# A change to a kernel

A Trainium2 kernel in raw Bass. Each change is traced through the code before it is run; then its result is given, and at the end why.

## The inputs

From the reference program:

~~~python
D_MODEL = 1024
BATCH = 1
SEQ = 512
DEPTH = 2
CHUNK = 64
N_META = 16
Q_BLOCK = 128
N_MIXERS = 3
NEG_INF = -1e30
REL_BUCKETS = 32
REL_MAX_DIST = 128
REL_HEADS = 16
D_FF = 2816
A_HEADS = 8
A_HD = 64
A_VD = 2 * A_HD
B_HEADS = 16
B_Q_RANK = 256
B_KV_RANK = 256
B_VD = 64
IDX_HEADS = 8
IDX_DIM = 64
TOPK_MAX = 256
C_Q_HEADS = 16
C_KV_HEADS = 2
C_GROUP = C_Q_HEADS // C_KV_HEADS
C_HD = 64
WINDOW = 128
WINDOW_CHUNKS = -(-WINDOW // CHUNK)
C_BEHIND = WINDOW_CHUNKS * CHUNK
DEPTH_2 = 1
HEAD_DIM = 64
ATTN_PATTERNS = ((128, 1), (512, 4), (2048, 16))
N_PATTERNS = 3
HEADS_PER_PATTERN = 4
N_ATTN_HEADS = N_PATTERNS * HEADS_PER_PATTERN
ATTN_WIDTH = N_ATTN_HEADS * HEAD_DIM
ATTN_OUT_WIDTH = HEADS_PER_PATTERN * HEAD_DIM
N_KEYS = ATTN_PATTERNS[0][0] // ATTN_PATTERNS[0][1] + 1
REL_MAX_DIST_2 = 2048
SSM_GROUP = 16
SSM_STATE = 64
SSM_WIDTH = 512
SSM_GROUPS = SSM_WIDTH // SSM_GROUP
DT_MIN = 1e-3
DT_MAX = 1e-1
MEM_LEN = 256
XATTN_HEADS = 4
XATTN_HEAD_DIM = 128
def setup_inputs(seed=0):
    out = dict(first_inputs(seed))
    for name, value in second_inputs(seed + 1).items():
        if name != "x":
            out[name + "_2"] = value
    return out
def setup_inputs(seed=0):
    import zlib
    import numpy as np
    out = dict(_drawn_inputs(seed))
    spreads = {}
    factors = {'a_lambda': 3.415,
     'b_q_norm': 8.0,
     'ffn1_norm_2': 8.0,
     'mix_norm_2': 8.0,
     'ssm_a_re_2': 64.0,
     'ssm_a_im_2': 35.472,
     'ssm_log_dt_2': 41.12,
     'ssm_b_re_2': 52.808,
     'ssm_b_im_2': 50.616,
     'ssm_c_re_2': 51.896,
     'ssm_c_im_2': 50.04,
     'mem_norm_2': 8.0,
     'ffn2_norm_2': 24.288,
     'final_norm_2': 7.944,
     'rel_table_2': 3.618}
    for name, (base, spread) in spreads.items():
        noise = np.random.default_rng([zlib.crc32(name.encode()), seed]).standard_normal(out[name].shape)
        drawn = base * np.exp(spread * noise) if base else spread * noise
        out[name] = __import__('jax').numpy.asarray(drawn.astype(out[name].dtype))
    for name, factor in factors.items():
        out[name] = (out[name] * factor).astype(out[name].dtype)
    return out
~~~

## The kernel

This version passes the check below. Parts that the changes do not touch are left out, as marked.

~~~python
import math
from contextlib import ExitStack
import numpy as np
import concourse.bass as bass
from concourse import mybir
F32 = mybir.dt.float32
F32R = mybir.dt.float32r
I32 = mybir.dt.int32
ALU = mybir.AluOpType
ACT = mybir.ActivationFunctionType
AX = mybir.AxisListType
P = 128
D = 1024
KC = D // P
META = 16
SEQ = 512
TOK = META + SEQ
# ... lines 18 to 29 left out
MEM = 256
# ... lines 31 to 41 left out
def split_tokens(n):
    return [(0, n)] if n <= 512 else [(0, n // 2), (n // 2, n // 2)]
def folded(ap, n):
    return ap.rearrange("p (a c) -> p a c", a=len(split_tokens(n)))
def build(nc, x_t, meta_t, mem_t, bias_onehot, dil_onehot, rel_bias, dil_table, gains, wi, wo, w_out,
# ... lines 47 to 49 left out
    with top:
        def sb(ctx, name, shape, dt=F32):
            return ctx.enter_context(nc.sbuf_tensor(name, shape, dt))
        retired = []
        def sems(ctx, names):
            got = [ctx.enter_context(nc.semaphore(n)) for n in names.split()]
            with nc.Block() as block:
                @block.gpsimd
                def _(pool):
                    for s in retired:
                        pool.sem_clear(s)
                    for s in got:
                        pool.sem_inc(s, 1)
            retired.clear()
            ctx.callback(retired.extend, got)
            return got
        acc = top.enter_context(nc.psum_tensor("acc", [P, 8, 512], F32))
# ... lines 67 to 80 left out
        gate_dram = nc.dram_tensor("gate_scratch", (3 * KC, P, SEQ), F32, kind="Internal").ap()
        GATES_HELD = 4
        gates_stored = [top.enter_context(nc.semaphore(f"gates_stored{n}")) for n in range(GATES_HELD)]
        with ExitStack() as st:
# ... lines 85 to 94 left out
            with nc.Block() as block:
                @block.sync
                def _(sp):
                    sp.dma_start(table[:, :], rel_bias).then_inc(loaded, 16)
                    sp.dma_start(onehot[:, :], bias_onehot).then_inc(loaded, 16)
                    sp.dma_start(d_table[0:BUCKETS, :], dil_table).then_inc(loaded, 16)
                    sp.dma_start(d_onehot[:, :], dil_onehot).then_inc(loaded, 16)
                    sp.dma_start(h[:, :, META:TOK], x_t).then_inc(moved, 16)
                    sp.dma_start(h[:, :, 0:META], meta_t).then_inc(moved, 16)
                    sp.dma_start(gain[:, :, :], gains).then_inc(moved, 16)
                    sp.wait_ge(vec_ev, 1 + len(cuts_b) + len(cuts_d))
                    sp.dma_start(bias_dram, bias_v[:, :]).then_inc(vec_stored, 16)
                    sp.dma_start(dil_dram, dil_v[:, :]).then_inc(vec_stored, 16)
                    sp.wait_ge(moved, 49)
                    sp.wait_ge(vec_stored, 32)
                @block.gpsimd
                def _(pool):
                    pool.memset(ones[:, :], 1.0)
                    pool.memset(eps_t[:, :], EPS)
                    pool.memset(ident[:, :], 0.0).then_inc(zeroed, 1)
                    pool.wait_ge(zeroed, 2)
                    pool.affine_select(out=ident[:, :], in_=ident[:, :], compare_op=ALU.not_equal, fill=1.0,
                                       base=0, pattern=[[-1, P]], channel_multiplier=1)
                @block.vector
                def _(dve):
                    dve.memset(ones64[:, :], 0.0)
                    dve.drain()
                    dve.memset(ones64[0:64, 0:64], 1.0)
                    dve.memset(ones64[64:P, 64:P], 1.0)
                    dve.memset(d_table[BUCKETS:BUCKETS + 1, :], MASKED).then_inc(filled, 1)
                    for n, (a, w) in enumerate(cuts_b):
                        dve.wait_ge(vec_mm, 1 + n + 1)
                        dve.tensor_copy(bias_v[:, a:a + w], acc[0:HEADS, n, 0:w]).then_inc(vec_ev, 1)
                    for n, (a, w) in enumerate(cuts_d):
                        dve.wait_ge(vec_mm, 1 + len(cuts_b) + n + 1)
                        dve.tensor_copy(dil_v[:, a:a + w], acc[0:12, len(cuts_b) + n, 0:w]).then_inc(vec_ev, 1)
                @block.tensor
                def _(pe):
                    pe.wait_ge(loaded, 65)
                    pe.wait_ge(filled, 2)
                    for n, (a, w) in enumerate(cuts_b):
                        pe.matmul(acc[0:HEADS, n, 0:w], table[:, :], onehot[:, a:a + w],
                                  start=True, stop=True).then_inc(vec_mm, 1)
                    for n, (a, w) in enumerate(cuts_d):
                        pe.matmul(acc[0:12, len(cuts_b) + n, 0:w], d_table[:, :], d_onehot[:, a:a + w],
                                  start=True, stop=True).then_inc(vec_mm, 1)
        def norm_stage(g, tag, src, at, n, dst, chunks=KC):
            with ExitStack() as st:
# ... lines 143 to 147 left out
                pieces = split_tokens(n)
# ... lines 149 to 151 left out
                    def _(act):
                        for c in range(chunks):
                            if c >= 2:
                                act.wait_ge(summed, 1 + c - 1)
                            act.activation(sq[:, c % 2, :], src[:, c, at:at + n], ACT.Square).then_inc(squared, 1)
                        act.wait_ge(summed, 1 + chunks)
                        act.activation(folded(std[:, :], n), acc[:, 0:len(pieces), 0:wide], ACT.Sqrt,
                                       scale=1.0 / (chunks * P), bias=eps_t[:, :]).then_inc(rooted, 1)
                    @block.tensor
                    def _(pe):
                        for c in range(chunks):
                            pe.wait_ge(squared, 1 + c + 1)
                            for b, (a, w) in enumerate(pieces):
                                last = pe.matmul(acc[:, b, 0:w], ones[:, :], sq[:, c % 2, a:a + w],
                                                 start=c == 0, stop=c == chunks - 1)
                            last.then_inc(summed, 1)
                    @block.vector
                    def _(dve):
                        dve.wait_ge(rooted, 2)
                        dve.reciprocal(rstd[:, :], std[:, :])
                        dve.drain()
                        for c in range(chunks):
                            dve.scalar_tensor_tensor(dst[:, c, :], src[:, c, at:at + n], gain[:, g, c:c + 1],
                                                     rstd[:, :], ALU.mult, ALU.mult)
# ... lines 176 to 185 left out
        def ffn_stage(tag, at, n, parts, beside=()):
            pieces = split_tokens(n)
# ... lines 188 to 190 left out
            UP, DN = KC * 2 * P, HF * P
            LOADS, SLOT_LOADS = FC + 2 * KC, HF + KC
            FIRST = (4, 2)
            EXTRA = sum(FIRST) - 2
            last_part = len(parts) - 1
            with ExitStack() as st:
# ... lines 197 to 200 left out
                raw = sb(st, tag + "raw", [P, 2, UP])
                wh = sb(st, tag + "wh", [P, 2, UP], F32R)
                wl = sb(st, tag + "wl", [P, 2, UP], F32R)
# ... lines 204 to 206 left out
                gate = sb(st, tag + "gate", [P, n])
# ... lines 208 to 214 left out
                landed = [w0, w1]
# ... lines 216 to 224 left out
                def piece(b, j):
                    w_ = UP // FIRST[b]
# ... lines 227 to 229 left out
                with nc.Block() as block:
# ... lines 231 to 335 left out
                    def _(act):
                        def round_weights(b, n_, count):
                            act.wait_ge(landed[b], count)
                            act.activation(wh[:, b, 0:n_], raw[:, b, 0:n_], ACT.Copy).then_inc(rounded, 1)
# ... lines 340 to 346 left out
                        def square(p, k):
                            if p or k >= 2:
                                act.wait_ge(sq_on, 1 + (KC - 1) * p + max(k - 2, min(k // 2, 1)))
                            act.activation(sq[:, k % 2, :], h[:, k, at:at + n], ACT.Square).then_inc(squared, 1)
# ... lines 351 to 354 left out
                        def chunk(p, i, b, size):
# ... lines 356 to 359 left out
                            act.activation(silu[:, :], gate[:, :], ACT.Silu).then_inc(up_silu, 1)
# ... lines 361 to 401 left out
                    def _(dve):
                        def split_weights(b, n_, done):
                            dve.wait_ge(rounded, done)
                            dve.tensor_tensor(wl[:, b, 0:n_], raw[:, b, 0:n_], wh[:, b, 0:n_].bitcast(F32),
                                              ALU.subtract).then_inc(split, 1)
                        def split_piece(b, j):
                            dve.wait_ge(rounded, piece_done(b, j))
                            dve.tensor_tensor(wl[:, b, piece(b, j)], raw[:, b, piece(b, j)],
                                              wh[:, b, piece(b, j)].bitcast(F32), ALU.subtract).then_inc(split, 1)
                        def rest_of_x(p, k):
                            dve.wait_ge(x_hi, 1 + KC * p + k + 1)
                            dve.scalar_tensor_tensor(xl[:, k, :], h[:, k, at:at + n], gain[:, parts[p][1], k:k + 1],
                                                     xh[:, k, :].bitcast(F32), ALU.mult,
                                                     ALU.subtract).then_inc(x_lo, 1)
# ... lines 416 to 425 left out
                        def chunk(p, i, b, size):
                            f = 2 * i + b
                            base = up_base(p, b)
                            dve.wait_ge(up_mm, 1 + FC * p + f + 1)
                            dve.tensor_tensor(folded(gate[:, :], n), acc[:, base:base + np_, 0:wide],
                                              folded(rstd[:, :], n), ALU.mult).then_inc(up_gate, 1)
                            dve.tensor_tensor(folded(prod[:, :], n), acc[:, base + 2:base + 2 + np_, 0:wide],
# ... lines 433 to 438 left out
                            gf = bass.ds(f, 1)
                            dve.tensor_tensor(gl[:, gf, :].rearrange("p a c -> p (a c)"), prod[:, :],
                                              gh[:, gf, :].rearrange("p a c -> p (a c)").bitcast(F32),
                                              ALU.subtract).then_inc(g_lo, 1)
                            dve.drain()
                        dve.sem_inc(dn_h, 1)
# ... lines 445 to 460 left out
                        for p in range(len(parts)):
# ... lines 462 to 464 left out
                            with dve.Fori(0, HF - 1) as i:
# ... lines 466 to 469 left out
                            for c in range(KC):
# ... lines 471 to 476 left out
                                for q, (t0, w) in enumerate(pieces):
                                    hv = h[:, c, at + t0:at + t0 + w]
                                    last = dve.scalar_tensor_tensor(
                                        hv, acc[:, down_base(p) + 2 * (c % 2) + q, 0:w], 0.5, hv, ALU.mult, ALU.add)
# ... lines 481 to 483 left out
                                if more and c >= 1:
                                    rest_of_x(p + 1, c - 1)
                                    add_square(p + 1, c - 1)
                                if c < KC - 1:
                                    split_weights(1, DN, loads_done(p, FC + 2 * c + 3))
                            if more:
# ... lines 490 to 533 stand in the diff
                                                     [[BIAS_LEN - 1, P], [P * BIAS_LEN, HEADS], [1, TOK]])
                                ).then_inc(sem_, 16)
        BIAS0 = META + (QT - 1) * P
        META_TILE = (META, 0, META, BIAS0)
        REAL_TILES = [(P, META + i * P, META + (i + 1) * P, BIAS0 - META - i * P) for i in range(QT)]
        def key_tiles(keys):
            return [(j, min(P, keys - j * P)) for j in range(-(-keys // P))]
        def diff_stage():
            REAL = range(1, QT + 1)
            HD3, CH = 3 * A_HEADS, KC * P
            NW = HD3 + KC
            RING = 4
            with ExitStack() as st:
                xh = sb(st, "a_xh", [P, KC, TOK], F32R)
                xl = sb(st, "a_xl", [P, KC, TOK], F32R)
                raw = sb(st, "a_raw", [P, RING, CH])
                wh = sb(st, "a_wh", [P, RING, CH], F32R)
                wl = sb(st, "a_wl", [P, RING, CH], F32R)
# ... lines 552 to 581 left out
                names = ("c_in c_bw c_dot c_exp c_mask w0 w1 w2 w3 rounded split sq_a sq_d nsum nroot normed x_hi x_lo_d "
                         "x_lo_p proj_mm ev_q ev_v summed rooted qk_on v_turn v_nat scored logits expd weighed turned "
                         "pt_there pv_mm o_sq o_sum o_root o_on m_scored m_logits m_expd m_weighed m_turned m_pt m_pv "
                         "m_sq m_sum m_root m_on oh ol hm lm added")
                (c_in, c_bw, c_dot, c_exp, c_mask, w0, w1, w2, w3, rounded, split, sq_a, sq_d, nsum, nroot, normed, x_hi,
                 x_lo_d, x_lo_p, proj_mm, ev_q, ev_v, summed, rooted, qk_on, v_turn, v_nat, scored, logits, expd, weighed,
                 turned, pt_there, pv_mm, o_sq, o_sum, o_root, o_on, m_scored, m_logits, m_expd, m_weighed, m_turned,
                 m_pt, m_pv, m_sq, m_sum, m_root, m_on, oh, ol, hm, lm, added) = sems(
                    st, " ".join("a_" + s for s in names.split()))
                there = [w0, w1, w2, w3]
                pieces = split_tokens(TOK)
# ... lines 593 to 602 left out
                with nc.Block() as block:
                    @block.sync
                    def _(sp):
                        def weights(c):
                            if c < HD3:
                                src = a_qkv[c // 3].rearrange("p (k s n) -> p k s n", k=KC, s=3)[:, :, c % 3, :]
                                to = raw[:, c % RING, :].rearrange("p (k n) -> p k n", k=KC)
                            else:
                                src, to = w_out[0, c - HD3], raw[:, c % RING, :]
                            sp.dma_start(to, src).then_inc(there[c % RING], 16)
                        for c in range(RING):
                            weights(c)
                        sp.dma_start(lam_in[:, :, :], bass.AP(a_lambda.tensor, 0, [[0, P], [64, 4], [1, 64]])
# ... lines 616 to 619 left out
                        for c in range(RING, NW):
                            sp.wait_ge(split, 1 + c - RING + 1)
                            weights(c)
                    @block.gpsimd
                    def _(pool):
                        def split_weights(c):
                            pool.wait_ge(rounded, 1 + c + 1)
                            pool.tensor_tensor(wl[:, c % RING, :], raw[:, c % RING, :],
                                               wh[:, c % RING, :].bitcast(F32), ALU.subtract).then_inc(split, 1)
                        for c in range(2):
                            split_weights(c)
                        for k in range(1, KC, 2):
                            pool.wait_ge(x_hi, 1 + k + 1)
                            pool.tensor_tensor(xl[:, k, :], lg[:, 0, 1, :], xh[:, k, :].bitcast(F32),
                                               ALU.subtract).then_inc(x_lo_p, 1)
                        for c in range(2, NW):
                            split_weights(c)
                    @block.tensor
                    def _(pe):
                        def product(c, b, to, first=False):
                            a, n = pieces[b]
                            for k in range(KC):
                                if first:
                                    pe.wait_ge((x_lo_d, x_lo_p)[k % 2], 1 + k // 2 + 1)
                                ks = slice(k * P, k * P + P)
# ... lines 645 to 649 left out
                        def projected(n, s, halves=(0, 1)):
                            c = 3 * n + s
                            pe.wait_ge(split, 1 + c + 1)
# ... lines 653 to 672 left out
                        def scores(n, t):
                            u, at0 = n % 2, score_at(t)
# ... lines 675 to 787 left out
                        for c in range(KC):
# ... lines 789 to 791 left out
                            for b in range(2):
                                a, n = pieces[b]
                                for k in range(KC):
                                    if c == 0 and b == 0:
                                        pe.wait_ge(ol, 1 + k + 1)
                                    ks = slice(k * P, k * P + P)
# ... lines 798 to 803 left out
                    def _(act):
                        def round_weights(c):
                            act.wait_ge(there[c % RING], 1 + 16 * (c // RING + 1))
                            act.activation(wh[:, c % RING, :], raw[:, c % RING, :], ACT.Copy).then_inc(rounded, 1)
                        def take_product(n, s):
                            c = 3 * n + s
                            act.wait_ge(proj_mm, 1 + c + 1)
                            src = acc[:, 0:2, 0:wide]
# ... lines 812 to 1088 left out
        def latents(st, qn, ckv, vals, g_lat, kidx, widx, qidx, eps_q, bw, c_bw, w_uq, uq_there):
# ... lines 1090 to 1117 left out
            with nc.Block() as block:
                @block.sync
                def _(sp):
                    sp.dma_start(w_i[:, :], b_idx).then_inc(there_i, 16)
                    sp.dma_start(g_lat[:, :, :], b_gains).then_inc(there_g, 16)
                    sp.dma_start(w[:, 0:2, :], b_in[0:2].rearrange("c p n -> p c n")).then_inc(there_cq, 16)
                    sp.dma_start(w[:, 2:4, :], b_in[2:4].rearrange("c p n -> p c n")).then_inc(there_kv, 16)
                    sp.dma_start(w_q[:, :], b_qidx).then_inc(there_q, 16)
                    sp.dma_start(uv[:, :, :], b_uv.rearrange("h p n -> p h n")).then_inc(there_uv, 16)
                    for hd in range(3):
                        sp.dma_start(w_uq[:, hd, :], b_uq[hd]).then_inc(uq_there[hd], 16)
                    load_bias(sp, bw, c_bw)
# ... lines 1130 to 1203 left out
                def _(act):
# ... lines 1205 to 1224 left out
                    for c, bank in enumerate((6, 0)):
                        act.wait_ge(kv_mm, 1 + c + 1)
                        src = acc[:, bank:bank + np_, 0:wide]
# ... lines 1228 to 1286 left out
        def latent_heads(st, qn, ckv, vals, g_lat, kidx, widx, qidx, eps_q, mb, mix, bw, c_bw, early, w_uq, uq_there):
# ... lines 1288 to 1323 left out
            with nc.Block() as block:
                @block.sync
                def _(sp):
                    for hd in range(3, B_HEADS):
                        sp.wait_ge(q_mm, 1 + hd - 2)
                        sp.dma_start(w_uq[:, hd % 3, :], b_uq[hd]).then_inc(uq_there[hd % 3], 16)
                    sp.wait_ge(ssq_mm, 1 + B_HEADS)
                    for c in range(KC):
                        if c >= 2:
                            sp.wait_ge(o_mm, 1 + c - 1)
                        sp.dma_start(w_o[:, c % 2, :], w_out[1, c]).then_inc(wo_there[c % 2], 16)
                @block.gpsimd
                def _(pool):
                    for hd in range(B_HEADS):
                        pool.wait_ge(squared, 1 + hd + 1)
                        if hd >= 2:
                            pool.wait_ge(ssq_mm, 1 + hd - 1)
                        pool.tensor_tensor(sq_sum[:, hd % 2, :], sq[:, hd % 2, 0, :], sq[:, hd % 2, 1, :],
                                           ALU.add).then_inc(added_sq, 1)
                @block.tensor
                def _(pe):
# ... lines 1345 to 1417 left out
                    for c in range(KC):
# ... lines 1419 to 1426 left out
                        last.then_inc(o_mm, 1)
                @block.scalar
                def _(act):
# ... lines 1430 to 1458 left out
                    def spread(g):
# ... lines 1460 to 1466 left out
                        src = acc[0:rest, 4 + g % 2, full * P:(full + 1) * P] if full < 4 else \
                            acc[0:rest, 6 + g % 2, P:2 * P]
                        act.activation(pt[0:rest, g % 2, full, :], src, ACT.Copy).then_inc(pt_ready, 1)
# ... lines 1470 to 1485 left out
                def _(dve):
                    for n, (i, hd, a, b) in enumerate(jobs):
# ... lines 1488 to 1501 left out
                        with dve.Fori(0, TOPK // 8):
# ... lines 1503 to 1529 left out
                    def weigh(g):
# ... lines 1531 to 1534 left out
                        dve.tensor_scalar(diag[:, s, :], ident[:, :], rden[:, s:s + 1], None,
                                          ALU.mult).then_inc(weights, 1)
                    logit(0)
                    logit(1)
                    for g in range(LAST):
                        weigh(g)
                        if g + 2 < LAST:
                            logit(g + 2)
                    for c in range(KC):
                        dve.wait_ge(o_mm, 1 + c + 1)
                        dve.tensor_tensor(h[:, c, META:], acc[:, OUT_BANK[c % 2], :], h[:, c, META:],
# ... lines 1546 to 1563 stand in the diff
            COARSE = SEQ // FINE
            ROUND = 1.5 * 2 ** 23
            (DT, X, K, R, Q, Z, MAG, ANG, SIN, HALF, COS, NR, NI, DEN, C_RE, C_IM, T0, T1, T2, T3) = range(20)
            GATES = 3 * KC
            GATE_BANK = (6, 7)
            EARLY = 3
            u = sb(st, "s_u_t", [P, 4, SEQ])
# ... lines 1571 to 1574 left out
            gates = sb(st, "s_gates", [P, GATES_HELD, SEQ])
# ... lines 1576 to 1583 left out
            groups = sb(st, "s_groups", [P, 8])
# ... lines 1585 to 1593 left out
            part = work[:, 0:4, :]
            xs = work[:, 6:10, :].rearrange("p (j r) t -> p j r t", j=2)
            turns = w[:, 0:3, :].rearrange("p k (r t) -> p k r t", r=2)
            (c_in, u_there, gw0, gw1, gw2, sq_a, sq_d, summed, rooted, normed, u_mm, u_ready, b_wid, c_wid, b_turned,
             c_turned, b_taken, c_taken, ang, sins, shape, phased, spun, rotated, bu_mm, scanned, y_mm, y_pre,
             gate_mm, gated, steady) = sems(
                st, " ".join("s_" + s for s in
                             "c_in u_there gw0 gw1 gw2 sq_a sq_d summed rooted normed u_mm u_ready b_wid c_wid b_turned "
                             "c_turned b_taken c_taken ang sins shape phased spun rotated bu_mm scanned y_mm "
                             "y_pre gate_mm gated steady".split()))
            gate_there = [gw0, gw1, gw2]
            at_step = [[n for n in range(EARLY, GATES) if (n - EARLY) * SC // (GATES - EARLY) == s] for s in range(SC)]
            with nc.Block() as block:
                @block.sync
                def _(sp):
                    def store_gate(sp, n):
                        sp.wait_ge(gated, 1 + n + 1)
                        sp.dma_start(gate_dram[n], gates[:, n % GATES_HELD, :]).then_inc(gates_stored[n % GATES_HELD], 16)
# ... lines 1612 to 1625 left out
                def _(pool):
                    pool.memset(groups[:, :], 1.0).then_inc(shape, 1)
                    pool.wait_ge(shape, 2)
                    pool.affine_select(out=groups[:, :], in_=groups[:, :], compare_op=ALU.is_ge, fill=0.0, base=0,
                                       pattern=[[-16, 8]], channel_multiplier=1).then_inc(shape, 1)
                    pool.wait_ge(shape, 3)
                    pool.affine_select(out=groups[:, :], in_=groups[:, :], compare_op=ALU.is_ge, fill=0.0, base=15,
# ... lines 1633 to 1637 left out
                    def double(table, k, n):
                        def by(r):
                            return phase[:, k, r, :].unsqueeze(2).to_broadcast([P, SC, n])
                        t = spare[:, 0:SC * n].rearrange("p (s n) -> p s n", s=SC)
                        for r, x, y, op in ((0, 0, 1, ALU.subtract), (1, 1, 0, ALU.add)):
                            pool.tensor_tensor(table[:, r, :, n:2 * n], table[:, 0, :, 0:n], by(x), ALU.mult)
                            pool.tensor_tensor(t, table[:, 1, :, 0:n], by(y), ALU.mult)
# ... lines 1645 to 1673 left out
                def _(pe):
# ... lines 1675 to 1686 left out
                    def gate(n):
                        pe.wait_ge(gate_there[n % 3], 1 + 16 * (n // 3 + 1))
                        if n >= 2:
                            pe.wait_ge(gated, 1 + n - 1)
# ... lines 1691 to 1739 left out
                def _(act):
# ... lines 1741 to 1753 left out
                    def gate(n):
# ... lines 1755 to 1773 left out
                def _(dve):
# ... lines 1775 to 1786 left out
                    def rounded(to, x, times):
# ... lines 1788 to 1932 left out
        def heads_stage(st, xn, at_, xa):
            NEAR, CH, RING, PAIRS = SEQ + 3, KC * P, 4, SLOTS // 2
# ... lines 1935 to 2006 left out
            with nc.Block() as block:
# ... lines 2008 to 2042 left out
                def _(pool):
                    for j in range(len(chunks)):
                        pool.wait_ge(rounded, 1 + j + 1)
                        pool.tensor_tensor(wl[:, j % RING, :], raw[:, j % RING, :],
                                           wh[:, j % RING, :].bitcast(F32), ALU.subtract).then_inc(split, 1)
                @block.tensor
                def _(pe):
                    def product(j, to, hi, lo, first=False):
                        for k in range(KC):
                            if first:
                                pe.wait_ge(x_lo, 1 + k + 1)
                            ks = slice(k * P, k * P + P)
# ... lines 2055 to 2074 left out
                    def turn_values(u):
# ... lines 2076 to 2084 left out
                        src = xvt[:, u[1] % 2, :] if u[0] == "xkv" else vt
# ... lines 2086 to 2212 left out
                def _(act):
                    def round_weights(j):
                        act.wait_ge(there[j % RING], landed(j))
                        act.activation(wh[:, j % RING, :], raw[:, j % RING, :], ACT.Copy).then_inc(rounded, 1)
# ... lines 2217 to 2282 left out
                    for n in range(SLOTS):
# ... lines 2284 to 2295 left out
                        if n == 0:
                            act.wait_ge(c_mem, 17)
                            for k in range(KC):
                                act.activation(mh[:, k, :], mem[:, k, :], ACT.Copy, scale=gain[:, 10, k:k + 1]
                                               ).then_inc(m_hi, 1)
# ... lines 2301 to 2304 left out
                        if n == 0:
                            act.wait_ge(m_lo, 1 + KC)
# ... lines 2307 to 2337 left out
                def _(dve):
# ... lines 2339 to 2373 left out
                    def give(n):
                        dve.wait_ge(pv_mm, 1 + step(n, 3) + 1)
                        dve.tensor_copy(by_class(at_[64 * (n % 2):64 * (n % 2) + 64, n // 2, :]),
# ... lines 2377 to 2388 left out
                    def mem_give(n):
                        dve.wait_ge(x_pv, 1 + n + 1)
                        dve.tensor_copy(xa[:, n, :], acc[:, O_BANK, :]).then_inc(x_took, 1)
                    for k in range(KC):
                        dve.wait_ge(x_hi, 1 + k + 1)
                        dve.tensor_tensor(xl[:, k, :], xn[:, k, :], xh[:, k, :].bitcast(F32), ALU.subtract
# ... lines 2395 to 2399 left out
                    for n in range(SLOTS):
# ... lines 2401 to 2409 left out
                        if n == 0:
                            for k in range(KC):
                                dve.wait_ge(m_hi, 1 + k + 1)
                                dve.scalar_tensor_tensor(ml[:, k, :], mem[:, k, :], gain[:, 10, k:k + 1],
                                                         mh[:, k, :].bitcast(F32), ALU.mult, ALU.subtract
                                                         ).then_inc(m_lo, 1)
# ... lines 2416 to 2436 left out
                    mem_give(0)
                    mem_max(2)
                    mem_weigh(2)
                    mem_give(1)
                    take(u0 + 3)
                    mem_max(3)
# ... lines 2443 to 2526 stand in the diff
        diff_stage()
        ffn_stage("fb_", 0, TOK, [(1, 2), (2, 3)])
        dsa_stage()
        ffn_stage("fd_", META, SEQ, [(3, 5), (4, 6)])
        mixer_stage()
        ffn_stage("ff_", META, SEQ, [(5, 8)])
        with ExitStack() as st:
            y = sb(st, "y_out", [P, KC, SEQ])
            norm_stage(9, "fin_", h, META, SEQ, dst=y)
            done, = sems(st, "out_done")
            with nc.Block() as block:
                @block.sync
                def _(sp):
                    sp.dma_start(out, y[:, :, :]).then_inc(done, 16)
                    sp.wait_ge(done, 17)
                    sp.wait_ge(bias_there, 16 * HEADS)
                    sp.wait_ge(dil_there, 48 * SLOTS)
def one_hot(rel, mask, rows):
    out = np.zeros((rows, len(rel)), np.float32)
    for x, (b, m) in enumerate(zip(rel, mask)):
# ... lines 2547 to 2579 left out
def arrays_of(_np, i):
# ... lines 2581 to 2595 left out
    w_out = _np.stack([tiles(w, [span(c * P, P) for c in range(KC)])
                       for w in (i["w_out"][0], i["w_out"][1], i["w_out_2"][0])])
# ... lines 2598 to 2611 left out
    w2 = i["w_in_2"][0]
    s_u = tiles(w2, [span(c * P, P) for c in range(4)])
    st = lambda v: v.reshape(SC, P).T
# ... lines 2615 to 2633 left out
    merge_w = _np.stack([_np.concatenate(
# ... lines 2635 to 2658 left out
~~~

## The check

Each version is built for the chip and then run in the instruction-level simulator with its race detector on. The run must end, and the outputs must be finite and agree with the reference within bounds. A version can fail by a data race, a semaphore race, a deadlock, NaN or inf, wrong values, a read of memory that it has not written, or a refusal by the build. The simulator fills memory that was never written with NaN and refuses most reads of bytes that still belong to an earlier tile.

## Change 1, to the kernel above

~~~diff
--- before.py
+++ after.py
@@ -490,44 +490,6 @@
                                 rest_of_x(p + 1, KC - 1)
                                 add_square(p + 1, KC - 1)
                                 split_weights(1, UP, loads_done(p + 1, 1))
-        def project_stage(w_dram, tag, src, at, n):
-            pieces = split_tokens(n)
-            with ExitStack() as st:
-                w = sb(st, tag + "w", [P, 2, KC * P])
-                w0, w1, mm, added = sems(st, " ".join(tag + s for s in "w0 w1 mm added".split()))
-                landed = [w0, w1]
-                with nc.Block() as block:
-                    @block.sync
-                    def _(sp):
-                        for b in range(2):
-                            sp.dma_start(w[:, b, :], w_dram[b]).then_inc(landed[b], 16)
-                        with sp.Fori(0, KC // 2 - 1) as i:
-                            for b in range(2):
-                                sp.wait_ge(mm, 1 + 2 * i + b + 1)
-                                sp.dma_start(w[:, b, :], w_dram[bass.ds(2 * i + b + 2, 1)].rearrange(
-                                    "a p n -> p (a n)")).then_inc(landed[b], 16)
-                    @block.tensor
-                    def _(pe):
-                        with pe.Fori(0, KC // 2) as i:
-                            for b in range(2):
-                                pe.wait_ge(landed[b], 1 + 16 * (i + 1))
-                                pe.wait_ge(added, 1 + 2 * i + b)
-                                for q, (t0, wd) in enumerate(pieces):
-                                    for k in range(KC):
-                                        last = pe.matmul(acc[:, 2 * b + q, 0:wd], w[:, b, k * P:(k + 1) * P],
-                                                         src[:, k, t0:t0 + wd], start=k == 0, stop=k == KC - 1)
-                                last.then_inc(mm, 1)
-                    @block.vector
-                    def _(dve):
-                        dve.sem_inc(added, 1)
-                        with dve.Fori(0, KC // 2) as i:
-                            for b in range(2):
-                                dve.wait_ge(mm, 1 + 2 * i + b + 1)
-                                for q, (t0, wd) in enumerate(pieces):
-                                    hv = h[:, bass.ds(2 * i + b, 1), at + t0:at + t0 + wd].rearrange(
-                                        "p o c -> p (o c)")
-                                    last = dve.tensor_tensor(hv, acc[:, 2 * b + q, 0:wd], hv, ALU.add)
-                                last.then_inc(added, 1)
         def load_bias(block_eng, bw, sem_):
             block_eng.wait_ge(bias_there, 16 * HEADS)
             block_eng.dma_start(bw[:, :, :], bass.AP(bias_rows.tensor, P - 1,
@@ -1546,18 +1508,16 @@
                                           ALU.add).then_inc(o_added, 1)
         def mixer_stage():
             with ExitStack() as st:
-                xn = sb(st, "m_xn", [P, KC, SEQ])
+                yg = sb(st, "m_yg", [P, 4, SEQ])
+                at_ = sb(st, "m_at", [P, 2, SEQ])
+                xa = sb(st, "m_xa", [P, 4, SEQ])
                 with ExitStack() as s1:
-                    yg = sb(s1, "m_yg", [P, 4, SEQ])
+                    xn = sb(s1, "m_xn", [P, KC, SEQ])
                     with ExitStack() as s2:
                         scan_stage(s2, xn, yg)
-                    at_ = sb(s1, "m_at", [P, 2, SEQ])
-                    xa = sb(s1, "m_xa", [P, 4, SEQ])
                     with ExitStack() as s2:
                         heads_stage(s2, xn, at_, xa)
-                    with ExitStack() as s2:
-                        merge_stage(s2, yg, at_, xa, xn)
-                project_stage(w_out[2], "m_p_", xn, META, SEQ)
+                out_stage(yg, at_, xa)
         def scan_stage(st, xn, yg):
             LEVELS = (SEQ - 1).bit_length()
             FINE = 32
@@ -2443,84 +2403,165 @@
                     mem_weigh(3)
                     mem_give(2)
                     mem_give(3)
-        def merge_stage(st, yg, at_, xa, m):
-            groups = [(yg, 4)] * 2 + [(at_, 2), (xa, 4)]
-            NG = len(groups)
-            W = sum(n for _, n in groups) * P
-            w = sb(st, "g_w", [P, 2, W])
-            gates = sb(st, "g_gates", [P, 2, 3, SEQ])
-            sig = sb(st, "g_sig", [P, 2, SEQ])
-            part = sb(st, "g_part", [P, 3, SEQ])
-            w0, w1, t0, t1, mm, gated, used, merged = sems(st, "g_w0 g_w1 g_t0 g_t1 g_mm g_gated g_used g_merged")
-            landed = [w0, w1]
-            gates_there = [t0, t1]
-            GLU = 1
-            with nc.Block() as block:
-                @block.sync
-                def _(sp):
-                    for s in gates_stored:
-                        sp.wait_ge(s, 16 * 3 * KC // GATES_HELD)
-                    for b in range(2):
-                        sp.dma_start(w[:, b, :], merge_w[b]).then_inc(landed[b], 16)
-                        sp.dma_start(gates[:, b, :, :], gate_dram[3 * b:3 * b + 3].rearrange("a p n -> p a n")
-                                     ).then_inc(gates_there[b], 16)
-                    with sp.Fori(0, KC // 2 - 1) as i:
-                        for b in range(2):
-                            sp.wait_ge(mm, 1 + NG * (2 * i + b + 1))
-                            sp.dma_start(w[:, b, :], merge_w[bass.ds(2 * i + b + 2, 1)].rearrange(
-                                "a p n -> p (a n)")).then_inc(landed[b], 16)
-                            sp.wait_ge(merged, 1 + 2 * i + b + 2)
-                            sp.dma_start(gates[:, b, :, :], gate_dram[bass.ds(6 * i + 3 * b + 6, 3)].rearrange(
-                                "a p n -> p a n")).then_inc(gates_there[b], 16)
-                @block.tensor
-                def _(pe):
-                    with pe.Fori(0, KC // 2) as i:
-                        for b in range(2):
-                            c = 2 * i + b
-                            pe.wait_ge(landed[b], 1 + 16 * (i + 1))
-                            at0 = 0
-                            for g, (src, n) in enumerate(groups):
-                                if g == GLU:
-                                    pe.wait_ge(gated, 1 + c)
-                                else:
-                                    pe.wait_ge(used, 1 + 3 * c)
+        def out_stage(yg, at_, xa):
+            GROUPS_ = [("yg", 4), ("yg", 4), ("at", 2), ("xa", 4)]
+            NG, GLU = len(GROUPS_), 1
+            W = sum(n for _, n in GROUPS_) * P
+            RING, HELD = 3, 2
+            PARTS = {"yg": (yg, 4, 0), "at": (at_, 2, 4), "xa": (xa, 4, 6)}
+            with ExitStack() as st:
+                sh = sb(st, "g_sh", [P, 10, SEQ], F32R)
+                sl = sb(st, "g_sl", [P, 10, SEQ], F32R)
+                mh = sb(st, "g_mh", [P, KC, SEQ], F32R)
+                ml = sb(st, "g_ml", [P, KC, SEQ], F32R)
+                raw = sb(st, "g_raw", [P, RING, W])
+                wh = sb(st, "g_wh", [P, RING, W], F32R)
+                wl = sb(st, "g_wl", [P, RING, W], F32R)
+                gates = sb(st, "g_gates", [P, HELD, 3, SEQ])
+                sig = sb(st, "g_sig", [P, 2, SEQ])
+                part = sb(st, "g_part", [P, 3, SEQ])
+                m = sb(st, "g_m", [P, 2, SEQ])
+                names = "w0 w1 w2 t0 t1 rounded split s_hi s_lo mm gated used merged m_hi m_lo o_mm added"
+                (w0, w1, w2, t0, t1, rounded, split, s_hi, s_lo, mm, gated, used, merged, m_hi, m_lo, o_mm, added) = sems(
+                    st, " ".join("g_" + x for x in names.split()))
+                there, gates_there = [w0, w1, w2], [t0, t1]
+                NW = 2 * KC
+                def width(j):
+                    return W if j < KC else KC * P
+                with nc.Block() as block:
+                    @block.sync
+                    def _(sp):
+                        def weights(j):
+                            sp.dma_start(raw[:, j % RING, 0:width(j)], merge_w[j] if j < KC else w_out[2, j - KC]
+                                         ).then_inc(there[j % RING], 16)
+                        def load_gates(c):
+                            sp.dma_start(gates[:, c % HELD, :, :], gate_dram[3 * c:3 * c + 3].rearrange("a p n -> p a n")
+                                         ).then_inc(gates_there[c % HELD], 16)
+                        weights(0)
+                        for s in gates_stored:
+                            sp.wait_ge(s, 16 * 3 * KC // GATES_HELD)
+                        load_gates(0)
+                        for j in range(1, RING):
+                            weights(j)
+                        load_gates(1)
+                        for j in range(RING, NW):
+                            sp.wait_ge(split, 1 + j - RING + 1)
+                            weights(j)
+                            c = j - RING + HELD
+                            if c < KC:
+                                sp.wait_ge(merged, 1 + c - HELD + 1)
+                                load_gates(c)
+                    @block.gpsimd
+                    def _(pool):
+                        for j in range(NW):
+                            s, w_ = j % RING, width(j)
+                            pool.wait_ge(rounded, 1 + j + 1)
+                            pool.tensor_tensor(wl[:, s, 0:w_], raw[:, s, 0:w_], wh[:, s, 0:w_].bitcast(F32),
+                                               ALU.subtract).then_inc(split, 1)
+                    @block.tensor
+                    def _(pe):
+                        def merge(c):
+                            at0, s = 0, c % RING
+                            pe.wait_ge(split, 1 + c + 1)
+                            for g, (name, n) in enumerate(GROUPS_):
+                                _, _, base = PARTS[name]
+                                if c >= 2:
+                                    pe.wait_ge(gated if g == GLU else used,
+                                               1 + c - 1 if g == GLU else 1 + 3 * (c - 1))
                                 for k in range(n):
-                                    last = pe.matmul(acc[:, 4 * b + g, :], w[:, b, at0 + k * P:at0 + (k + 1) * P],
-                                                     src[:, k, :], start=k == 0, stop=k == n - 1)
+                                    if c == 0:
+                                        pe.wait_ge(s_lo, 1 + base + k + 1)
+                                    ks = slice(at0 + k * P, at0 + (k + 1) * P)
+                                    for x, src in ((wh, sh), (wh, sl), (wl, sh)):
+                                        last = pe.matmul(acc[:, 4 * (c % 2) + g, :], x[:, s, ks], src[:, base + k, :],
+                                                         start=k == 0 and x is wh and src is sh,
+                                                         stop=k == n - 1 and x is wl)
                                 last.then_inc(mm, 1)
                                 at0 += n * P
-                @block.scalar
-                def _(act):
-                    act.sem_inc(gated, 1)
-                    with act.Fori(0, KC // 2) as i:
-                        for b in range(2):
-                            c = 2 * i + b
-                            act.wait_ge(merged, 1 + c)
+                        for c in range(KC):
+                            merge(c)
+                        for c in range(KC):
+                            s = (KC + c) % RING
+                            pe.wait_ge(split, 1 + KC + c + 1)
+                            if c >= 2:
+                                pe.wait_ge(added, 1 + c - 1)
+                            for k in range(KC):
+                                if c == 0:
+                                    pe.wait_ge(m_lo, 1 + k + 1)
+                                ks = slice(k * P, (k + 1) * P)
+                                for x, src in ((wh, mh), (wh, ml), (wl, mh)):
+                                    last = pe.matmul(acc[:, c % 2, :], x[:, s, ks], src[:, k, :],
+                                                     start=k == 0 and x is wh and src is mh,
+                                                     stop=k == KC - 1 and x is wl)
+                            last.then_inc(o_mm, 1)
+                    @block.scalar
+                    def _(act):
+                        def round_weights(j):
+                            s = j % RING
+                            act.wait_ge(there[s], 1 + 16 * (j // RING + 1))
+                            act.activation(wh[:, s, 0:width(j)], raw[:, s, 0:width(j)], ACT.Copy).then_inc(rounded, 1)
+                        def round_sources(name):
+                            src, n, base = PARTS[name]
+                            for k in range(n):
+                                act.activation(sh[:, base + k, :], src[:, k, :], ACT.Copy).then_inc(s_hi, 1)
+                        def round_merged(c):
+                            act.wait_ge(merged, 1 + c + 1)
+                            act.activation(mh[:, c, :], m[:, c % 2, :], ACT.Copy).then_inc(m_hi, 1)
+                        round_sources("yg")
+                        round_weights(0)
+                        round_sources("at")
+                        round_sources("xa")
+                        for j in range(1, RING):
+                            round_weights(j)
+                        for c in range(KC):
                             act.wait_ge(mm, 1 + NG * c + GLU + 1)
-                            act.activation(sig[:, b, :], acc[:, 4 * b + GLU, :], ACT.Sigmoid).then_inc(gated, 1)
-                @block.vector
-                def _(dve):
-                    dve.sem_inc(used, 3)
-                    dve.sem_inc(merged, 1)
-                    with dve.Fori(0, KC // 2) as i:
-                        for b in range(2):
-                            c = 2 * i + b
-                            gate = gates[:, b, :, :]
-                            dve.wait_ge(gates_there[b], 1 + 16 * (i + 1))
+                            if c >= 2:
+                                act.wait_ge(merged, 1 + c - 1)
+                            act.activation(sig[:, c % 2, :], acc[:, 4 * (c % 2) + GLU, :], ACT.Sigmoid).then_inc(gated, 1)
+                            if c:
+                                round_merged(c - 1)
+                            act.wait_ge(mm, 1 + NG * (c + 1))
+                            round_weights(c + RING)
+                        round_merged(KC - 1)
+                        for j in range(KC + RING, NW):
+                            act.wait_ge(o_mm, 1 + j - KC - RING + 1)
+                            round_weights(j)
+                    @block.vector
+                    def _(dve):
+                        def rest_of_sources(name):
+                            src, n, base = PARTS[name]
+                            for k in range(n):
+                                dve.wait_ge(s_hi, 1 + base + k + 1)
+                                dve.tensor_tensor(sl[:, base + k, :], src[:, k, :], sh[:, base + k, :].bitcast(F32),
+                                                  ALU.subtract).then_inc(s_lo, 1)
+                        def rest_of_merged(c):
+                            dve.wait_ge(m_hi, 1 + c + 1)
+                            dve.tensor_tensor(ml[:, c, :], m[:, c % 2, :], mh[:, c, :].bitcast(F32),
+                                              ALU.subtract).then_inc(m_lo, 1)
+                        for name in ("yg", "at", "xa"):
+                            rest_of_sources(name)
+                        for c in range(KC):
+                            b = c % 2
+                            gate = gates[:, c % HELD, :, :]
+                            dve.wait_ge(gates_there[c % HELD], 1 + 16 * (c // HELD + 1))
                             for n, (g, by) in enumerate(((0, None), (2, 1), (3, 2))):
                                 dve.wait_ge(mm, 1 + NG * c + g + 1)
                                 if n == 0:
-                                    dve.wait_ge(gated, 1 + c + 2)
+                                    dve.wait_ge(gated, 1 + c + 1)
                                 dve.tensor_tensor(part[:, n, :], acc[:, 4 * b + g, :],
-                                                  sig[:, b, :] if n == 0 else gate[:, by, :],
-                                                  ALU.mult).then_inc(used, 1)
+                                                  sig[:, b, :] if n == 0 else gate[:, by, :], ALU.mult).then_inc(used, 1)
                             dve.drain()
                             dve.tensor_tensor(part[:, 0, :], part[:, 0, :], gate[:, 0, :], ALU.mult)
                             dve.tensor_tensor(part[:, 1, :], part[:, 1, :], part[:, 2, :], ALU.add)
+                            if c:
+                                rest_of_merged(c - 1)
                             dve.drain()
-                            dve.tensor_tensor(m[:, bass.ds(c, 1), :].rearrange("p a c -> p (a c)"), part[:, 0, :],
-                                              part[:, 1, :], ALU.add).then_inc(merged, 1)
+                            dve.tensor_tensor(m[:, b, :], part[:, 0, :], part[:, 1, :], ALU.add).then_inc(merged, 1)
                             dve.drain()
+                        rest_of_merged(KC - 1)
+                        for c in range(KC):
+                            dve.wait_ge(o_mm, 1 + c + 1)
+                            dve.tensor_tensor(h[:, c, META:], acc[:, c % 2, :], h[:, c, META:], ALU.add).then_inc(added, 1)
         ffn_stage("fa_", 0, TOK, [(0, 0)],
                   beside=[(n, (replicate_heads, n)) for n in range(HEADS // 2)]
                   + [(HEADS // 2 + n, (replicate_slot, n)) for n in range(SLOTS)])
~~~

### Trace

1. Hunks in order.
 - Hunk 1 deletes `project_stage` (its buffers, two-slot weights, waits on `mm` and `added`).
 - Hunk 2 hoists `yg`, `at_`, `xa` to the outer stack, puts `xn` in `s1`, and calls `out_stage(yg, at_, xa)` after `s1` closes.
 - Hunk 3 replaces `merge_stage` by `out_stage`: F32R pairs `sh/sl`, `mh/ml`, `wh/wl`; a 3-slot `raw` ring; 2-slot `gates`, `sig`, `m`; 17 semaphores; merge banks `4*(c%2)+g`; output banks `c % 2`.

2. Hunk 2, lifetime. `xn` is now gone when `out_stage` runs. Does anything there read it? The merged result goes to `m[:, c % 2, :]`, then `mh`, `ml`; `xn` is not named. `yg` is filled by the scan stage, `at_` and `xa` by `give` and `mem_give` in the heads stage, all in earlier blocks. Closed.

3. Space for `out_stage`, in bytes per partition. `sh`+`sl` 40960; `mh`+`ml` 32768; `raw`+`wh`+`wl` with W = 14*128 = 1792 give 3*21504 = 64512; `gates` 12288; `sig` 4096; `part` 6144; `m` 4096. Sum 164864. Adding `yg`, `at_`, `xa` (20480) and `h` (16896) gives 202240; constants add about 2 KB. The Trainium skill's SBUF page leaves about 208 KiB usable, 212992, so this fits by more than 8 KiB, unless a hidden top-level tile is large. The scan stage grows by 12288 for `at_` and `xa`; its total cannot be formed because its lines are left out.

4. Weight ring. `weights(j)` for j = 3 waits `split` 2, so Pool has finished chunk 0 and both readers of `raw` slot 0 are done (Pool itself waited `rounded`). For j = 8: `split` 7, chunk 5, slot 2. For j = 15: `split` 14, chunk 12, slot 0. `there` thresholds: j = 0 wants 17, j = 3 wants 33, j = 15 wants 97 on w0, its sixth load. Closed.

5. Reuse of `wh` and `wl`. `round_weights(c + RING)` follows `mm` at 1+4(c+1), so merge c has finished with slot c%3; c = 0 overwrites slot 0 after `mm` 5, and c = 7 writes j = 10, slot 1, after merge 7. For j = 11 the wait is `o_mm` 2, output chunk 0, whose weights are j = 8, slot 2. For j = 15, `o_mm` 6 covers output chunk 4, j = 12, slot 0. Pool writes `wl` only after `rounded`, so it inherits this. No early overwrite.

6. Could the queues lock? At ACT trip c, `sig` needs merge c's GLU group and, from c = 2, merged chunk c-2. It then rounds merged c-1, which needs DVE's chunk c-1. That in turn needs `m_hi` of chunk c-2, raised in ACT trip c-1. Sync reaches `weights(c+3)` after `load_gates(c+1)`, which waits for merged chunk c-1, already met. PE merge c needs `split` through c, from ACT trip c-3. At the tail, ACT's j = 11 waits for output chunk 0, which needs `m_lo` through chunk 7; `round_merged(7)` precedes that wait. No cycle.

7. Sources, gates and `m`. The first PE trip waits `s_lo` 1+base+k+1 per chunk: 2 for `yg` 0, 6 for `at` 0, 8 for `xa` 0, 11 at the end, and DVE raises it in that order. Gates for c = 2 load after `merged` 2, past chunk 0's last gate read; DVE wants 33 on t0. For `m` at c = 2, slot 0 was read by ACT before `m_hi` 2 and by DVE in trip 1, followed by a drain. `part` reads and writes are separated by drains. Closed.

8. Merge banks. At c = 2, groups 0, 2, 3 wait `used` 4 (chunk 0's three reads) and GLU waits `gated` 2 (chunk 0's sigmoid). At c = 7: `used` 19, meaning chunks 0 to 5, and `gated` 7, also chunks 0 to 5. Since merge 7 uses banks 4 to 7, chunk 5's readers are the right ones. PE therefore leaves the merge loop with no knowledge of chunk 6's reads of banks 0 to 3.

9. What then protects bank 0 from output chunk 0? The output writes `acc[:, c % 2, :]`, and `if c >= 2: pe.wait_ge(added, 1 + c - 1)` does nothing at c = 0 or 1. At c = 0 the remaining waits are `split` 10 and `m_lo` 2. Chunk 6's group 0 occupied bank 4*(6%2)+0 = 0, and DVE reads it as `acc[:, 4 * b + g, :]` with b = 0, g = 0.

10. Does `split` 10 order that read indirectly? Split 10 is weight j = 8. Its rounding sits in ACT trip c = 5, behind `mm` 25 and `round_merged(4)`. Its load sits behind `load_gates(6)`, which waits `merged` 6, chunk 4. Neither reaches DVE chunk 6. The deleted design had a block boundary between merge and projection; here both loops share one block, so that join is absent.

11. Does `m_lo` order it? For k = 0 the threshold is 2, chunk 0's remainder, produced in DVE trip 1. Thresholds 3, 4, 5, 6 for k = 1 to 4 come from trips 2 to 5. Only k = 5, threshold 7, comes from trip 6, after that trip's bank reads. Thus the k = 0 matmul with `start=True` can write bank 0 on all quadrants while DVE's chunk 6 read is still pending. Merge 7 delays it in time but is no ordering. The Trainium skill's PSUM page says a TensorE write and a VectorE read of one bank and quadrant must be kept apart by a semaphore.

12. Neighbours. Bank 1 held chunk 6's GLU group, read by ACT in trip 6; output chunk 1 waits `split` 11, j = 9, rounded at the end of ACT trip 6, so that one is ordered. From output c = 2, `added` 2 covers the earlier DVE read of bank 0. The hole is solely bank 0 at output c = 0, k = 0 to 4.

13. Operands are legal: Pool touches only SBUF, each matmul fills one 512-column bank, and DVE has one PSUM input. Weighing: values likely come out right in ordinary timing because merge 7 is long, and deadlock is excluded by step 6. The unordered pair in steps 9 to 11 exists on every schedule, and a race detector should report it. A space refusal in the scan stage stays a small unknown. The forecast is a data race between the output loop's first matmul into PSUM bank 0 and DVE's read of merge chunk 6.

Verdict before the run: it fails with a data race (chance of passing: 12 in 100).

### Result

The version failed with a data race.

~~~text
PsumBankConflict: PSUM bank conflict (core 0): PE WRITE(acc) and the earlier DVE READ(acc) both use PSUM bank 0, partitions 0-31, and nothing orders them: the earlier instruction is DVE instruction #2376 and engine PE is only synchronized with DVE instructions through #2371.
Prior Instruction I-16861 : DVE TensorTensor wait:S[g_gated]>=8 out=[dt.float32@g_part_set:[[1536, 128], [1, 512]]] in=[dt.float32@acc_set:[[4096, 128], [1, 512]], dt.float32@g_sig_set:[[1024, 128], [1, 512]]] op=AluOpType.mult  update:S[g_used]++1
Current Instruction I-16435 :  PE Matmult wait:S[g_m_lo]>=2 out=[dt.float32@acc_set:[[4096, 128], [1, 512]]] in=[dt.float32r@g_mh_set:[[4096, 128], [1, 512]], dt.float32r@g_wh_set+3584:[[5376, 128], [1, 128]]] start_tensor_calc=True stop_tensor_calc=False tile_size=(128, 128) tile_position=(0, 0) 
~~~

## Trying a fix

Steps 9 to 11 found this. The DVE read waits `g_gated` 8, so it is merge chunk 6, group 0; the PE write waits `g_m_lo` 2 and reads `g_wh_set+3584`, slot 2, so it is output chunk 0, k = 0. PE needs a wait on `used`.

~~~diff
--- before.py
+++ after.py
@@ -2484,4 +2484,6 @@
                             s = (KC + c) % RING
                             pe.wait_ge(split, 1 + KC + c + 1)
+                            if c == 0:
+                                pe.wait_ge(used, 1 + 3 * (KC - 1))
                             if c >= 2:
                                 pe.wait_ge(added, 1 + c - 1)
~~~

`used` 22 counts DVE's three reads for each of merge chunks 0 to 6, so bank 0 is free before output chunk 0. Chunk 7's later increments follow the counted ones on DVE. Those reads need only merges and gates already reachable, so no cycle arises. Bank 1 stays ordered through `split` 11. No buffer or semaphore is added; the remaining risk is a fault hidden behind the first, such as numeric bounds or left-out lines. Chance of passing: 90 in 100.

The patched version passed the check.

The pass confirms that `used` 22 orders the bank 0 read before output chunk 0, with nothing hidden behind it; the patched version was not run on a chip. The patch cures the fault. `used` 20 would cover group 0; 22 also waits for the reads of banks 2 and 3, which the output loop does not write. It gives up the overlap of output chunk 0's first matmuls with those reads. No other place needs mending.

## Why change 1 failed

The Trainium skill's PSUM page decides it: a TensorE write and a VectorE read of one bank and quadrant need a semaphore between them. Before the change, `merge_stage` and `project_stage` ran in separate blocks, and that join kept them apart. On a chip the overlap could bring wrong values or `PSUM_COLLISION`; the long merge 7 may hide it.

The trace in hindsight. The forecast before the first run was right, by the true cause. Steps 8, 9 and 11 decided it, and they hold. The "about 2 KB" of constants in step 3 was a guess, and the scan stage's total rested on left-out lines; the patched version, which keeps the same buffers, shows that both fit as built. Its pass also agrees with step 6's finding of no lock-up and with step 12's claim that bank 0 was the sole hole.

To carry over. When two stages that stood in separate blocks are fused into one, list for each PSUM bank the last uses by each engine in the first loop, and check that the second loop's first use by another engine is ordered after them, by a wait of its own or through a chain of waits. Guards such as `if c >= 2` cover reuse only within the second loop.
